# A change to a kernel

A Trainium2 kernel in Tile. Each change is traced through the code before it is run; then its result is given, and at the end why.

## The inputs

From the reference program:

~~~python
D_MODEL = 2048
BATCH = 1
SEQ = 256
DEPTH = 1
ATTN_WIDTH = D_MODEL // 2
ATTN_HEAD_DIM = 128
N_ATTN_HEADS = ATTN_WIDTH // ATTN_HEAD_DIM
SSM_WIDTH = D_MODEL - ATTN_WIDTH
SSM_HEAD_DIM = 64
N_SSM_HEADS = SSM_WIDTH // SSM_HEAD_DIM
N_SSM_GROUPS = 2
SSM_HEADS_PER_GROUP = N_SSM_HEADS // N_SSM_GROUPS
D_STATE = 128
SSM_CONV = 4
SSM_CHUNK = 256
SSM_CONV_CH = SSM_WIDTH + 2 * N_SSM_GROUPS * D_STATE
MOBA_BLOCK = 256
MOBA_TOPK = 3
MOBA_Q_CHUNK = 32
REL_BUCKETS = 32
REL_MAX_DIST = 128
FFN_DIM = 5632
FFN_CONV = 3
IN_COLS = 3 * ATTN_WIDTH + 2 * SSM_WIDTH + 2 * N_SSM_GROUPS * D_STATE + N_SSM_HEADS
EPS = 1e-6
kernel_name = 'hymba_moba_ssd_convffn_adaln'
_drawn_inputs = setup_inputs
def setup_inputs(seed: int = 0) -> dict:
    key = jax.random.key(seed)
    ks = jax.random.split(key, 24)
    f32 = jnp.float32
    nrm = lambda k, shape, sc: jax.random.normal(k, shape, f32) * sc
    dt0 = jnp.exp(jax.random.uniform(ks[10], (DEPTH, N_SSM_HEADS), f32)
                  * (math.log(0.1) - math.log(0.001)) + math.log(0.001))
    return {
        'x': nrm(ks[0], (BATCH, SEQ, D_MODEL), 1.0),
        'c': nrm(ks[1], (BATCH, D_MODEL), 1.0),
        'w_ada': nrm(ks[2], (DEPTH, D_MODEL, 6 * D_MODEL), 0.5 * D_MODEL ** -0.5),
        'b_ada': nrm(ks[3], (DEPTH, 6 * D_MODEL), 0.01),
        'norm_mix_g': 1.0 + nrm(ks[4], (DEPTH, D_MODEL), 0.05),
        'w_in': nrm(ks[5], (DEPTH, D_MODEL, IN_COLS), D_MODEL ** -0.5),
        'rel_bias': nrm(ks[6], (REL_BUCKETS, N_ATTN_HEADS), 0.2),
        'attn_norm_g': 1.0 + nrm(ks[7], (DEPTH, ATTN_WIDTH), 0.05),
        'conv_ssm_w': nrm(ks[8], (DEPTH, SSM_CONV, SSM_CONV_CH), SSM_CONV ** -0.5),
        'conv_ssm_b': nrm(ks[9], (DEPTH, SSM_CONV_CH), 0.01),
        'dt_bias': dt0 + jnp.log(-jnp.expm1(-dt0)),
        'a_log': jnp.log(jax.random.uniform(ks[11], (DEPTH, N_SSM_HEADS), f32, 1.0, 16.0)),
        'd_skip': 1.0 + nrm(ks[12], (DEPTH, N_SSM_HEADS), 0.1),
        'ssm_norm_g': 1.0 + nrm(ks[13], (DEPTH, SSM_WIDTH), 0.05),
        'w_out': nrm(ks[14], (DEPTH, ATTN_WIDTH + SSM_WIDTH, D_MODEL), (ATTN_WIDTH + SSM_WIDTH) ** -0.5),
        'norm_ffn_g': 1.0 + nrm(ks[15], (DEPTH, D_MODEL), 0.05),
        'w_up': nrm(ks[16], (DEPTH, D_MODEL, 2 * FFN_DIM), D_MODEL ** -0.5),
        'conv_ffn_w': nrm(ks[17], (DEPTH, FFN_CONV, 2 * FFN_DIM), FFN_CONV ** -0.5),
        'conv_ffn_b': nrm(ks[18], (DEPTH, 2 * FFN_DIM), 0.01),
        'w_down': nrm(ks[19], (DEPTH, FFN_DIM, D_MODEL), FFN_DIM ** -0.5),
        'final_norm_g': 1.0 + nrm(ks[20], (D_MODEL,), 0.05),
    }
def setup_inputs(seed=0):
    import zlib
    import numpy as np
    out = dict(_drawn_inputs(seed))
    spreads = {}
    factors = {'b_ada': 3.818,
     'norm_mix_g': 3.261,
     'rel_bias': 2.914,
     'attn_norm_g': 5.412,
     'conv_ssm_b': 21.467,
     'd_skip': 111.785,
     'ssm_norm_g': 4.974,
     'norm_ffn_g': 3.674,
     'conv_ffn_b': 8.0}
    for name, (base, spread) in spreads.items():
        noise = np.random.default_rng([zlib.crc32(name.encode()), seed]).standard_normal(out[name].shape)
        drawn = base * np.exp(spread * noise) if base else spread * noise
        out[name] = __import__('jax').numpy.asarray(drawn.astype(out[name].dtype))
    for name, factor in factors.items():
        out[name] = (out[name] * factor).astype(out[name].dtype)
    return out
~~~

## The kernel

This version passes the check below.

~~~python
import math
from contextlib import ExitStack
import numpy as np
import concourse.bass as bass
import concourse.tile as tile
from concourse import mybir
from concourse._compat import with_exitstack
F32 = mybir.dt.float32
F32R = mybir.dt.float32r
AF = mybir.ActivationFunctionType
ALU = mybir.AluOpType
AX = mybir.AxisListType
P = 128
D = 2048
T = 256
KT = D // P
NH = 8
NSH = 16
FF = 5632
EPS = 1e-6
NHALF = 22
WU = 2080
HU = 1056
WSA = 2
NACC = 3
GX = 2
HP = 200
HPS = ('S0', 'S1', 'S2', 'T1', 'T2', 'N', 'NG', 'an', 'cb', 'dt')
NLEAD = 2
GROUPS = ([[2 * g, 16 + 2 * g, 2 * g + 1, 17 + 2 * g] for g in range(8)]
          + [[32 + 4 * g + i for i in range(4)] for g in range(4)]
          + [[48 + 2 * g, 64 + 2 * g, 49 + 2 * g, 65 + 2 * g] for g in range(8)]
          + [[80 + 4 * g + i for i in range(4)] for g in range(4)])
ON_PE = {2, 6, 9, 10, 11, 12, 13, 14, 16}
HEADS = [(h, 8 + h) for h in range(8)]
XS = [(24 + 2 * i, 25 + 2 * i) for i in range(4)]
BC = [(40, 41), (42, 43)]
ZP = [(32 + 2 * i, 33 + 2 * i) for i in range(4)]
def _r(a, b):
    return tuple(range(a, b))
CHUNKS = {"V": (0, 2, 4, 8, 12, 16), "Q": (0, 2, 4, 8, 12, 16), "B": (0, 4, 8, 12, 16), "Z": (0, 4, 8, 12, 16)}
PAIRS = {"Q": HEADS, "B": BC + XS, "Z": ZP}
def token(name):
    f, r = name[0], name[1:]
    if f in CHUNKS and "." in r:
        c, u = (int(n) for n in r.split("."))
        kts = _r(*CHUNKS[f][c:c + 2])
        n = len(kts)
        if f == "V":
            return "V", kts[2 * u:2 * u + 2], kts
        n = 8 // n
        return "W", tuple((p, kts) for p in PAIRS[f][u * n:u * n + n])
    f, *r = name.split(".")
    return (f,) + tuple(int(n) for n in r)
ORDER = """
late ada.0.0 ada.0.1 ada.0.2 H.0 ada.0.3 H.1 V0.0 Q0.0 ada.1.0 ada.1.1 ada.1.2 Q0.1 ada.1.3 H.2 H.3 ada.2.0 Q1.0
B0.2 ada.2.1 V1.0 Q1.1 ada.2.2 B0.0 ada.2.3 B0.1 ada.3.0 ada.3.1 ada.3.2 H.4 Z0.1 ada.3.3 H.5 H.6 Z0.0 H.7 V2.0
ada.4.0 V2.1 ada.4.1 Q2.0 Q2.3 ada.4.2 Q2.2 B1.1 ada.4.3 Q2.1 Z1.1 ada.5.0 B1.0 ada.5.1 Z1.0 H.9 ada.5.2 B1.2
ada.5.3 H.10 H.8 H.11 ada.6.0 ada.6.1 Q3.0 ada.6.2 V3.0 V3.1 Q3.2 Q3.1 ada.6.3 Q3.3 ada.7.0 B2.1 B2.0 ada.7.1
B2.2 ada.7.2 H.12 Z2.0 ada.7.3 H.14 open Z2.1 ada.8.0 ada.8.1 S0.0 H.13 H.15 S0.1 V4.0 ada.8.2 V4.1 ada.8.3 Q4.0
ada.9.0 Q4.1 S1.0 S0.2 S1.1 ada.9.1 S0.3 S2.0 S1.2 S0.4 ada.9.2 Q4.2 S1.3 S2.1 ada.9.3 B3.0 S0.5 S1.4 S2.2 S0.6
S1.5 S2.3 S0.7 ada.10.0 S2.4 ada.10.1 Q4.3 S1.6 dt S1.7 S2.5 ada.10.2 B3.1 ada.10.3 B3.2 ada.11.0 ada.11.1 S2.6
Z3.0 CS.0.8 S2.7 an ada.11.2 CS.8.12 Z3.1 cb.0 cb.1 ZS T1.0 T1.1 ada.11.3 O.0.0 ada.12.0 T2.0 T1.2 N.0 T2.1
ada.12.1 T1.3 O.0.1 ada.12.2 T2.2 N.1 N.2 T1.4 T2.3 N.3 O.0.2 ada.12.3 NG.0 T1.5 T2.4 O.0.3 N.4 T1.6 ada.13.0
T2.5 O.0.4 N.5 T1.7 ada.13.1 ada.13.2 O.0.5 T2.6 T2.7 N.6 O.0.6 ada.13.3 O.0.7 ada.14.0 N.7 ada.14.1 NG.1 close2
O.1.0 O.1.1 ada.14.2 O.1.2 ada.14.3 O.1.3 ada.15.0 O.1.4 ada.15.1 ada.15.2 O.1.5 O.1.6 ada.15.3 O.1.7
"""
PLAN = [token(n) for n in ORDER.split()]
CV = {}
_o = 0
for _n, _w in (("b_ada", 96), ("g_mix", 16), ("g_ffn", 16), ("g_fin", 16), ("g_attn", 8), ("g_ssm", 8),
               ("dskip", 8), ("cs_w", 48), ("cs_b", 12), ("cf_w", 264), ("cf_b", 88), ("dt_b", 16), ("a_log", 16)):
    CV[_n] = _o
    _o += _w
NV = _o
@with_exitstack
def hymba_layer(ctx, tc, xT, c_row, cT, w_ada, vecs, consts, relb, onehot, w_vdt, w_in, w_out, w_up1, w_up, w_dn, outT):
    nc = tc.nc
    dve, act, pool, pe = nc.vector, nc.scalar, nc.gpsimd, nc.tensor
    def mkpool(name, bufs=1, **kw):
        return ctx.enter_context(tc.tile_pool(name=name, bufs=bufs, **kw))
    cp = mkpool("const")
    wsp = mkpool("ws", 3)
    mkpool("pad0").tile([P, 16], F32, name="pad0")
    whp = mkpool("wh", 4)
    wlp = mkpool("wl", 4)
    mkpool("pad1").tile([P, 16], F32, name="pad1")
    tp = mkpool("tmp", 2)
    xp = mkpool("xres")
    psp = mkpool("psum", 5, space=bass.MemoryType.PSUM)
    dp = mkpool("dram", 1, space=bass.MemoryType.DRAM)
    mixctx = ExitStack()
    mp = mixctx.enter_context(tc.tile_pool(name="mix", bufs=1))
    actx = ExitStack()
    m2ctx = ExitStack()
    wsa = actx.enter_context(tc.tile_pool(name="wsa", bufs=WSA))
    wst = {"i": 0, "p": wsa, "pat": [0] * 3 + [1] * WSA}
    def ws_tile(name):
        p = wst["pat"][wst["i"] % len(wst["pat"])]
        wst["i"] += 1
        if p:
            return wst["p"].tile([P, WU], F32, tag="wsa", name=name)
        return wsp.tile([P, WU], F32, tag="ws", name=name)
    def acc_tile(name):
        return psp.tile([P, 512], F32, tag="acc", name=name, bufs=NACC)
    def aux_tile(name):
        return psp.tile([P, 512], F32, tag="aux", name=name, bufs=7 - NACC)
    def tmp(name, n=T, tag="t256", bufs=4, dt=F32):
        return tp.tile([P, n], dt, tag=tag, name=name, bufs=bufs)
    def mtmp(name, n, tag, bufs, dt=F32):
        return box["mt"].tile([P, n], dt, tag=tag, name=name, bufs=bufs)
    vec = cp.tile([P, NV], F32, name="vec")
    con = cp.tile([P, 640], F32, name="con")
    rb = cp.tile([33, NH], F32, name="rb")
    cb = cp.tile([P, D], F32, name="cb")
    ones = cp.tile([P, P], F32, name="ones")
    ct = cp.tile([P, KT], F32, name="ct")
    c32 = cp.tile([P, KT, 32], F32, name="c32")
    mod = cp.tile([P, 96], F32, name="mod")
    par = cp.tile([P, 96], F32, name="par")
    eps_t = cp.tile([P, 1], F32, name="eps_t")
    scr = cp.tile([P, 1], F32, name="scr")
    x = xp.tile([P, KT, T], F32, name="x")
    pool.memset(c32, 0.0)
    pool.memset(ones, 1.0)
    pool.memset(eps_t, EPS)
    crow = ws_tile("crow")
    nc.sync.dma_start(crow[0:1, 0:D], c_row)
    nc.sync.dma_start(ct, cT)
    for i in range(4):
        nc.sync.dma_start(x[:, 4 * i:4 * i + 4, :], xT[:, 4 * i:4 * i + 4, :])
    a00 = ws_tile("ada0_0")
    nc.sync.dma_start(a00[:, :D], w_ada[0])
    nc.sync.dma_start(vec[:, 0:112], vecs[:, 0:112])
    late = {}
    def late_loads():
        nc.sync.dma_start(vec[:, 112:NV], vecs[:, 112:NV])
        nc.sync.dma_start(con, consts)
        nc.sync.dma_start(rb, relb)
        late["oh"] = wsa.tile([P, 384], F32, tag="oh", name="oh")
        nc.sync.dma_start(late["oh"][0:33, 0:384], onehot)
    ident = con[:, 0:128]
    um = con[:, 256:512]
    flip = con[:, 512:640]
    tri_r = cp.tile([P, P], F32R, name="tri_r")
    ones_r = cp.tile([P, P], F32R, name="ones_r")
    act.activation(c32[:, :, 0], ct, AF.Silu)
    sqs = mp.tile([P, 3, 1024], F32, tag="cxs", name="sqs1")
    tot = sqs[:, 0, :]
    for i in range(4):
        sq = sqs[:, (0, 1, 2, 1)[i], :]
        act.activation(sq, x[:, 4 * i:4 * i + 4, :].rearrange("p k t -> p (k t)"), AF.Square)
        if i in (1, 2):
            dve.tensor_add(tot, tot, sq)
    dve.tensor_add(tot[:, 0:512], tot[:, 0:512], tot[:, 512:1024])
    for i in range(4):
        cps = aux_tile(f"cps{i}")
        pe.matmul(cps, ones[0:1, :], crow[0:1, i * 512:(i + 1) * 512], start=True, stop=True)
        act.activation(cb[:, i * 512:(i + 1) * 512], cps, AF.Silu)
    def V(name, i, n=1):
        return vec[:, CV[name] + i:CV[name] + i + n]
    ada_ps = {}
    def ada_load(g, i):
        ws = ws_tile(f"ada{g}_{i}")
        nc.sync.dma_start(ws[:, :D], w_ada[4 * g + i])
        return ws
    ada_pre = {(0, 0): a00}
    def ada_unit(g, i):
        ws = ada_pre.pop((g, i)) if (g, i) in ada_pre else ada_load(g, i)
        if g not in ON_PE:
            j = GROUPS[g][i]
            dve.scalar_tensor_tensor(ws[:, :D], ws[:, :D], 1.0, cb, op0=ALU.mult, op1=ALU.mult,
                                     accum_out=mod[:, j:j + 1])
            return
        if i == 0:
            ada_ps[g] = psp.tile([P, 512], F32, tag="ada", name=f"adp{g}", bufs=1)
        ps = ada_ps[g]
        for k in range(4):
            pe.matmul(ps[32 * k:32 * k + 32, :], c32[:, 4 * i + k, :], ws[:, k * 512:(k + 1) * 512],
                      start=i == 0, stop=i == 3)
        if i == 3:
            row = tmp(f"row{g}", 512, "row", 1)
            act.copy(row, ps)
            pc = aux_tile(f"adc{g}")
            for k in range(4):
                pe.matmul(pc[:, k:k + 1], row[:, k * P:(k + 1) * P], ones[:, 0:1], start=True, stop=True)
            t = GROUPS[g]
            if t[0] + 1 == t[1]:
                dve.tensor_copy(mod[:, t[0]:t[0] + 4], pc[:, 0:4])
            else:
                dve.tensor_copy(mod[:, t[0]:t[0] + 2], pc[:, 0:4:2])
                dve.tensor_copy(mod[:, t[1]:t[1] + 2], pc[:, 1:4:2])
    def ada_params(c0, k0, n, g):
        a, b = c0 * 16 + k0, (c0 + 1) * 16 + k0
        dve.tensor_add(par[:, a:a + n], mod[:, a:a + n], V("b_ada", a, n))
        dve.tensor_add(par[:, b:b + n], mod[:, b:b + n], V("b_ada", b, n))
        dve.scalar_tensor_tensor(par[:, b:b + n], par[:, b:b + n], 1.0, V(g, k0, n), op0=ALU.add, op1=ALU.mult)
    ada_next = [[8, 0]]
    def ada_some(n, last=24):
        for _ in range(n):
            g, i = ada_next[0]
            if g < last:
                ada_unit(g, i)
                ada_next[0] = [g, i + 1] if i < 3 else [g + 1, 0]
    preloaded = []
    def load_unit(src, n, name):
        ws = ws_tile("s_" + name)
        nc.sync.dma_start(ws[:, :n], src)
        return ws
    def hi_lo_part(ws, o, m, name):
        wh = whp.tile([P, HU], F32R, tag="wh", name=f"h{o}_" + name)
        wl = wlp.tile([P, HU], F32R, tag="wl", name=f"l{o}_" + name)
        act.copy(wh[:, :m], ws[:, o:o + m])
        dve.tensor_sub(wl[:, :m], ws[:, o:o + m], wh[:, :m].bitcast(F32))
        return wh, wl
    def get_unit(src, n, name):
        return preloaded.pop(0) if preloaded else load_unit(src, n, name)
    def weight_unit(src, n, name, hw=1024):
        ws = get_unit(src, n, name)
        parts = [hi_lo_part(ws, o, min(hw, n - o), name) for o in range(0, n, hw)]
        def block(i):
            wh, wl = parts[i * P // hw]
            j = i * P % hw
            return wh[:, j:j + P], wl[:, j:j + P]
        return parts, block
    def mm3(o, whs, wls, a, first, last):
        pe.matmul(o, whs, a[:, 0:T], start=first, stop=False)
        pe.matmul(o, whs, a[:, T:2 * T], start=False, stop=False)
        pe.matmul(o, wls, a[:, 0:T], start=False, stop=last)
    def gemm_pair(acc, unit, b0, acts, npair=2):
        blk = unit[1]
        n = len(acts)
        for w in range(npair):
            o = acc[:, w * T:(w + 1) * T]
            for i, a in enumerate(acts):
                mm3(o, *blk(b0 + w * n + i), a, i == 0, i == n - 1)
    def gemm_part(o, unit, acts, first, last):
        blk = unit[1]
        n = len(acts)
        for i, a in enumerate(acts):
            mm3(o, *blk(i), a, first and i == 0, last and i == n - 1)
    def rstd_of(ps, n, name):
        std = tmp("std_" + name, tag="std", bufs=1)
        act.activation(std, ps, AF.Sqrt, bias=eps_t, scale=1.0 / n)
        rs = tmp("rs_" + name, tag="rstd", bufs=2)
        dve.reciprocal(rs, std)
        return rs
    def sqrt_ready(dep):
        act.activation(scr, dep, AF.Sqrt, bias=eps_t, scale=0.0)
    def hilo(dst, t):
        act.copy(dst[:, 0:T], t)
        dve.tensor_sub(dst[:, T:2 * T], t, dst[:, 0:T].bitcast(F32))
    def ada_norm(dst, kt, rs, a, s, name):
        t = tmp("h_" + name)
        dve.scalar_tensor_tensor(t, x[:, kt, :], a, rs, op0=ALU.mult, op1=ALU.mult)
        act.activation(dst[:, 0:T], t, AF.Identity, bias=s)
        dve.scalar_tensor_tensor(dst[:, T:2 * T], t, s, dst[:, 0:T].bitcast(F32), op0=ALU.add, op1=ALU.subtract)
    hT = [mp.tile([P, n, 512], F32R, tag=f"hT{i}", name=f"hT{i}") for i, n in enumerate((8, 6, 2))]
    def hx(k):
        i = (k >= 8) + (k >= 14)
        return hT[i][:, k - (0, 8, 14)[i], :]
    cats = {}
    qk = [mp.tile([P, 512], F32, tag=f"qk{h}", name=f"qk{h}") for h in range(NH)]
    vdt = mp.tile([P, 2, 1040], F32, tag="vdt", name="vdt")
    sz = mp.tile([P, NH, T], F32, tag="sz", name="sz")
    box = {"W": 0}
    VS = ((0, 352), (352, 352), (704, 336))
    vacc = {}
    def v_unit(kts, chunk):
        c = chunk[0]
        first, last = kts[0] == c, kts[-1] == chunk[-1]
        if first:
            vacc[c] = [[(acc_tile if tt * 3 + i < NACC else aux_tile)(f"va{c}_{tt}_{i}") for i in range(3)] for tt in range(2)]
        va = vacc[c]
        o = kts[0] % 2 * 1040
        vw, _ = weight_unit(w_vdt[kts[0] // 2][:, o:o + 1040 * len(kts)], 1040 * len(kts), f"v{kts[0]}", 1040)
        for kk, kt in enumerate(kts):
            wh, wl = vw[kk]
            f, l = first and kk == 0, last and kk == len(kts) - 1
            for tt in range(2):
                hi = hx(kt)[:, tt * P:tt * P + P]
                lo = hx(kt)[:, T + tt * P:T + tt * P + P]
                for st in range(3):
                    for i, (o, n) in enumerate(VS):
                        s = slice(o, o + n)
                        pe.matmul(va[tt][i][:, :n], lo if st == 2 else hi, (wl if st == 1 else wh)[:, s],
                                  start=f and st == 0, stop=l and st == 2)
        if last:
            for tt in range(2):
                for i, (o, n) in enumerate(VS):
                    d = vdt[:, tt, o:o + n]
                    if c == 0:
                        act.copy(d, va[tt][i][:, :n])
                    else:
                        dve.tensor_add(d, d, va[tt][i][:, :n])
    def conv_pair(src, c0):
        for e in range(2):
            i = c0 + e
            u = src[:, e * T:(e + 1) * T]
            o = cxs[:, i, :]
            w = lambda k: V("cs_w", i * 4 + k)
            act.activation(o, u, AF.Identity, scale=w(3), bias=V("cs_b", i))
            for d in (1, 2, 3):
                dve.scalar_tensor_tensor(o[:, d:], u[:, :T - d], w(3 - d), o[:, d:], op0=ALU.mult, op1=ALU.add)
    def silu_cxs(a, b):
        act.activation(cxs[:, a:b, :], cxs[:, a:b, :], AF.Silu)
    def silu_sz():
        act.activation(sz, sz, AF.Silu)
    def finish_pair(pair, kts, acc):
        c = pair[0]
        if c < 8:
            d = qk[c]
            if kts[0] == 0:
                act.copy(d, acc)
            else:
                dve.tensor_add(d, d, acc)
        elif 32 <= c < 40:
            d = sz[:, c - 32:c - 30, :].rearrange("p a t -> p (a t)")
            if kts[0] == 0:
                act.copy(d, acc)
            else:
                dve.tensor_add(d, d, acc)
        else:
            i = c - 24 if c < 32 else c - 32
            d = cxs[:, i:i + 2, :].rearrange("p a t -> p (a t)")
            if kts[0] == 0:
                act.copy(d, acc)
            elif kts[-1] < KT - 1:
                dve.tensor_add(d, d, acc)
            else:
                u = mtmp(f"u{i}", 512, "u", 1)
                dve.tensor_add(u, d, acc)
                conv_pair(u, i)
    def w_unit(entries):
        u = weight_unit(w_in[box["W"]], 2048, f"w{box['W']}")
        box["W"] += 1
        b = 0
        for pair, kts in entries:
            acc = acc_tile(f"wa{pair[0]}_{kts[0]}")
            gemm_pair(acc, u, b, [hx(k) for k in kts], len(pair))
            b += len(pair) * len(kts)
            finish_pair(pair, kts, acc)
    def bias_table():
        frp = aux_tile("frp")
        pe.matmul(frp[0:NH, 0:384], rb, late["oh"][0:33, 0:384], start=True, stop=True)
        fr = wsa.tile([P, 384], F32, tag="fr", name="fr")
        dve.tensor_copy(fr[0:NH, 0:384], frp[0:NH, 0:384])
        frd = dp.tile([NH, 384], F32, name="frd")
        act.dma_start(frd, fr[0:NH, 0:384])
        dve.tensor_copy(tri_r, con[:, 128:256])
        dve.tensor_copy(ones_r, ones)
        box["frd"] = frd
    ISQ = 1.0 / math.sqrt(P)
    st = {}
    cat = {}
    def attn_s0(h):
        rev = mtmp(f"rev{h}", 256, "rev", 2)
        act.dma_start(rev, bass.AP(tensor=box["frd"].tensor, offset=box["frd"].offset + h * 384, ap=[[1, P], [1, 256]]))
        bp = aux_tile(f"bp{h}")
        pe.matmul(bp[:, 0:256], flip, rev, start=True, stop=True)
        bias = mtmp(f"bias{h}", 256, "bias", 2)
        act.copy(bias, bp[:, 0:256])
        st["b", h] = bias
    def attn_s1(h):
        bias = st["b", h]
        s = aux_tile(f"s{h}")
        q, k = qk[h][:, 0:T], qk[h][:, T:2 * T]
        pe.matmul(s[:, 0:256], q[:, 128:256], k, start=True, stop=True)
        pe.matmul(s[:, 256:384], q[:, 0:128], k[:, 0:128], start=True, stop=True)
        p = mtmp(f"p{h}", 384, "p", 3)
        dve.scalar_tensor_tensor(p[:, 0:256], s[:, 0:256], ISQ, bias, op0=ALU.mult, op1=ALU.add)
        dve.scalar_tensor_tensor(p[:, 256:384], s[:, 256:384], ISQ, bias[:, 128:256], op0=ALU.mult, op1=ALU.add)
        mx = mtmp(f"mx{h}", 2, "mx", 3)
        dve.tensor_reduce(mx[:, 0:1], p[:, 0:256], axis=AX.X, op=ALU.max, negate=True)
        dve.tensor_reduce(mx[:, 1:2], p[:, 256:384], axis=AX.X, op=ALU.max, negate=True)
        sm = mtmp(f"sm{h}", 2, "sm", 3)
        act.activation(p[:, 0:256], p[:, 0:256], AF.Exp, bias=mx[:, 0:1], accum_out=sm[:, 0:1])
        act.activation(p[:, 256:384], p[:, 256:384], AF.Exp, bias=mx[:, 1:2], accum_out=sm[:, 1:2])
        rc = mtmp(f"rc{h}", 2, "rc", 3)
        dve.reciprocal(rc, sm)
        act.activation(p[:, 0:256], p[:, 0:256], AF.Copy, scale=rc[:, 0:1])
        act.activation(p[:, 256:384], p[:, 256:384], AF.Copy, scale=rc[:, 1:2])
        st["p", h] = p
    def attn_s2(h):
        p = st["p", h]
        pt = aux_tile(f"pt{h}")
        pe.transpose(pt[:, 0:128], p[:, 256:384], ident)
        pe.transpose(pt[:, 128:256], p[:, 0:128], ident)
        pe.transpose(pt[:, 256:384], p[:, 128:256], ident)
        pts = mtmp(f"pts{h}", 384, "pts", 2)
        act.copy(pts, pt[:, 0:384])
        o = aux_tile(f"o{h}")
        pe.matmul(o[:, 0:256], vdt[:, 0, h * P:(h + 1) * P], pts[:, 0:256], start=True, stop=False)
        pe.matmul(o[:, 128:256], vdt[:, 1, h * P:(h + 1) * P], pts[:, 256:384], start=False, stop=True)
        cat[h] = mp.tile([P, 512], F32R, tag=f"qk{h}", name=f"cat{h}")
        t = tmp(f"at{h}")
        act.activation(t, o[:, 0:256], AF.Copy, scale=V("g_attn", h))
        sq = tmp(f"sqa{h}", tag="psq", bufs=2)
        act.activation(sq, o[:, 0:256], AF.Square)
        hilo(cat[h], t)
        if h == 0:
            dve.tensor_copy(box["sqa"], sq)
        else:
            dve.tensor_add(box["sqa"], box["sqa"], sq)
    def attn_norm():
        ps = aux_tile("rsa")
        pe.matmul(ps[:, 0:T], ones, box["sqa"], start=True, stop=True)
        box["rsa"] = rstd_of(ps[:, 0:T], 1024, "attn")
    dts = cp.tile([P, 2, NSH], F32, name="dts")
    ah = cp.tile([P, 2, NSH], F32R, name="ah")
    al = cp.tile([P, 2, NSH], F32R, name="al")
    def dt_chain():
        n = 2 * NSH
        f = lambda t: t.rearrange("p (a b) -> p a b", a=2)
        v = mtmp("dt_v", n, "dt0", 1)
        for tt in range(2):
            dve.tensor_add(v[:, tt * NSH:(tt + 1) * NSH], vdt[:, tt, 1024:1040], V("dt_b", 0, NSH))
        y = mtmp("dt_y", n, "dt1", 1)
        dve.scalar_tensor_tensor(y, v, -1.0, v, op0=ALU.mult, op1=ALU.max)
        act.activation(y, y, AF.Exp, scale=-1.0)
        q = mtmp("dt_q", n, "dt2", 1)
        dve.tensor_scalar(q, y, 2.0, None, op0=ALU.add)
        dve.reciprocal(q, q)
        s = mtmp("dt_s", n, "dt3", 1)
        dve.tensor_mul(s, y, q)
        s2 = mtmp("dt_s2", n, "dt4", 1)
        dve.tensor_mul(s2, s, s)
        r = mtmp("dt_r", n, "dt5", 1)
        dve.tensor_scalar(r, s2, 2.0 / 17, 2.0 / 15, op0=ALU.mult, op1=ALU.add)
        for m in (13, 11, 9, 7, 5, 3, 1):
            dve.tensor_mul(r, r, s2)
            dve.tensor_scalar(r, r, 2.0 / m, None, op0=ALU.add)
        dve.tensor_mul(r, r, s)
        dve.scalar_tensor_tensor(dts.rearrange("p a b -> p (a b)"), v, 0.0, r, op0=ALU.max, op1=ALU.add)
        ea = mtmp("dt_ea", NSH, "dt6", 1)
        act.activation(ea, V("a_log", 0, NSH), AF.Exp)
        a = mtmp("dt_a", n, "dt7", 1)
        for tt in range(2):
            dve.scalar_tensor_tensor(a[:, tt * NSH:(tt + 1) * NSH], dts[:, tt, :], -1.0, ea, op0=ALU.mult, op1=ALU.mult)
        dve.tensor_copy(ah, f(a))
        dve.tensor_sub(al, f(a), ah.bitcast(F32))
    def cb_group(g):
        ps = aux_tile(f"cb{g}")
        b, c = cxs[:, 8 + g, :], cxs[:, 10 + g, :]
        pe.matmul(ps[:, 0:256], b[:, 0:128], c, start=True, stop=True)
        pe.matmul(ps[:, 256:384], b[:, 128:256], c[:, 128:256], start=True, stop=True)
        dve.tensor_mul(box["cbm"][:, g, 0:256], ps[:, 0:256], um)
        dve.tensor_mul(box["cbm"][:, g, 256:384], ps[:, 256:384], um[:, 0:128])
    def xdt_ct(i):
        ps = aux_tile(f"xt{i}")
        for tt in range(2):
            pe.transpose(ps[:, tt * P:(tt + 1) * P], cxs[:, i, tt * P:(tt + 1) * P], ident)
        for tt in range(2):
            dve.tensor_mul(box["xdt"][:, tt, i * P:(i + 1) * P].rearrange("p (h c) -> p h c", h=2),
                           ps[:, tt * P:(tt + 1) * P].rearrange("p (h c) -> p h c", h=2),
                           dts[:, tt, 2 * i:2 * i + 2].unsqueeze(2).to_broadcast([P, 2, 64]))
    def ssd_s1(j):
        g = j // 4
        am = []
        for nm, a in (("h", ah), ("l", al)):
            r = box["am"][:, j % 2, 768 * (nm == "l"):768 * (nm == "l") + 768]
            m0, m1 = r[:, 0:512], r[:, 512:768]
            for e in range(2):
                h = 2 * j + e
                if nm == "h":
                    act.activation(m0[:, e * 256:(e + 1) * 256], um, AF.Copy, scale=a[:, 0, h:h + 1].bitcast(F32))
                    act.activation(m1[:, e * 128:(e + 1) * 128], um[:, 0:128], AF.Copy, scale=a[:, 1, h:h + 1].bitcast(F32))
                else:
                    dve.tensor_scalar(m0[:, e * 256:(e + 1) * 256], um, a[:, 0, h:h + 1].bitcast(F32), None, op0=ALU.mult)
                    dve.tensor_scalar(m1[:, e * 128:(e + 1) * 128], um[:, 0:128], a[:, 1, h:h + 1].bitcast(F32), None, op0=ALU.mult)
            am.append((m0, m1))
        s0 = aux_tile(f"sg0_{j}")
        s1 = aux_tile(f"sg1_{j}")
        up = s0.rearrange("p (h l) -> p h l", h=2)[:, :, 128:256]
        pe.matmul(s0, tri_r, am[0][0], start=True, stop=False)
        pe.matmul(s0, tri_r, am[1][0], start=False, stop=False)
        pe.matmul(up, ones_r, am[0][1].rearrange("p (h l) -> p h l", h=2), start=False, stop=False)
        pe.matmul(up, ones_r, am[1][1].rearrange("p (h l) -> p h l", h=2), start=False, stop=True)
        pe.matmul(s1[:, 0:256], tri_r, am[0][1], start=True, stop=False)
        pe.matmul(s1[:, 0:256], tri_r, am[1][1], start=False, stop=True)
        L = mtmp(f"L{j}", 768, "L", 2)
        L3 = L.rearrange("p (h l) -> p h l", h=2)
        act.activation(L3[:, :, 0:256], s0.rearrange("p (h l) -> p h l", h=2), AF.Exp)
        act.activation(L3[:, :, 256:384], s1[:, 0:256].rearrange("p (h l) -> p h l", h=2), AF.Exp)
        dve.tensor_mul(L3, L3, box["cbm"][:, g, :].unsqueeze(1).to_broadcast([P, 2, 384]))
        st["L", j] = L3
    def ssd_s2(j):
        L3 = st["L", j]
        y = aux_tile(f"y{j}")
        xdt = box["xdt"]
        for e in range(2):
            h = 2 * j + e
            o = y[e * 64:(e + 1) * 64, :]
            pe.matmul(o[:, 0:256], xdt[:, 0, h * 64:(h + 1) * 64], L3[:, e, 0:256], start=True, stop=False)
            pe.matmul(o[:, 128:256], xdt[:, 1, h * 64:(h + 1) * 64], L3[:, e, 256:384], start=False, stop=True)
        dve.scalar_tensor_tensor(cxs[:, j, :], cxs[:, j, :], V("dskip", j), y[:, 0:256], op0=ALU.mult, op1=ALU.add)
    sqx = cp.tile([P, T], F32, name="sqx")
    def sq_acc(i, name):
        if i == 0:
            act.activation(sqx, x[:, i, :], AF.Square)
        else:
            sq = tmp(f"sq_{name}", tag="psq", bufs=2)
            act.activation(sq, x[:, i, :], AF.Square)
            if i < 14:
                dve.tensor_add(sqx, sqx, sq)
            else:
                late_sq.append(sq)
    late_sq = []
    def cats_alloc():
        c = mp.tile([P, 8, 512], F32R, tag="hT0", name="cats")
        for k in range(8):
            cats[k] = c[:, k, :]
    def stats():
        ps = aux_tile("ssx")
        pe.matmul(ps[:, 0:T], ones, sqx, start=True, stop=False)
        pe.matmul(ps[:, 0:T], ones, late_sq[0], start=False, stop=False)
        pe.matmul(ps[:, 0:T], ones, late_sq[1], start=False, stop=True)
        late_sq.clear()
        return rstd_of(ps[:, 0:T], D, "x")
    def ssm_gate(k):
        dve.tensor_mul(cxs[:, k, :], cxs[:, k, :], sz[:, k, :])
        sq = tmp(f"sqs{k}", tag="psq", bufs=2)
        act.activation(sq, cxs[:, k, :], AF.Square)
        if k % 4 == 0:
            dve.tensor_copy(box["sqa"], sq)
        else:
            dve.tensor_add(box["sqa"], box["sqa"], sq)
    def ssm_group(g):
        if g == 0:
            cats_alloc()
        ssg = aux_tile(f"ssg{g}")
        pe.matmul(ssg[:, 0:T], ones, box["sqa"], start=True, stop=True)
        rg = rstd_of(ssg[:, 0:T], 512, f"ssm{g}")
        for i in range(4):
            k = 4 * g + i
            t = tmp(f"sn{k}")
            dve.scalar_tensor_tensor(t, cxs[:, k, :], V("g_ssm", k), rg, op0=ALU.mult, op1=ALU.mult)
            hilo(cats[k], t)
    def close2():
        m2ctx.close()
        wst["p"] = mixctx.enter_context(tc.tile_pool(name="wsb", bufs=3))
        wst["pat"] = [0, 0, 0, 1, 1, 1]
    def out_pair(half, i):
        if half == 0 and i == 0:
            dve.tensor_add(par[:, 32:48], mod[:, 32:48], V("b_ada", 32, 16))
        u = weight_unit(w_out[8 * half + i], 2048, f"o{half}_{i}")
        acc = acc_tile(f"oa{half}_{i}")
        gemm_pair(acc, u, 0, [cat[k] if half == 0 else cats[k] for k in range(8)])
        for e in range(2):
            k = 2 * i + e
            o, gate = acc[:, e * T:(e + 1) * T], par[:, 32 + k:33 + k]
            if half == 0:
                if e == 0:
                    t = box["ot"][:, i % 2, :]
                act.activation(t[:, e * T:(e + 1) * T], o, AF.Copy, scale=gate)
                if e == 1:
                    t2 = t.rearrange("p (e t) -> p e t", e=2)
                    dve.tensor_mul(t2, t2, box["rsa"].unsqueeze(1).to_broadcast([P, 2, T]))
                    dve.tensor_add(x[:, k - 1:k + 1, :], x[:, k - 1:k + 1, :], t2)
            else:
                dve.scalar_tensor_tensor(x[:, k, :], o, gate, x[:, k, :], op0=ALU.mult, op1=ALU.add)
                sq_acc(k, f"o{k}")
                if k == 0:
                    sqrt_ready(sqx[:, 0:1])
    def open_mix():
        actx.close()
        wst["pat"] = [0]
        mp2 = m2ctx.enter_context(tc.tile_pool(name="mix2", bufs=1))
        box["mt"] = m2ctx.enter_context(tc.tile_pool(name="mixtmp", bufs=1))
        box["sqa"] = mp2.tile([P, T], F32, tag="sqa", name="sqa")
        box["cbm"] = mp2.tile([P, 2, 384], F32, tag="cbm", name="cbm")
    def ada_step(g, i):
        ada_unit(g, i)
        if g < 8:
            if g in ON_PE:
                if i == 3:
                    ada_params(0, 2 * g, 2, "g_mix")
            elif i % 2:
                ada_params(0, 2 * g + i // 2, 1, "g_mix")
        else:
            ada_next[0] = [g, i + 1] if i < 3 else [g + 1, 0]
    def h_step(kt):
        ada_norm(hx(kt), kt, box["rs1"], par[:, 16 + kt:17 + kt], par[:, kt:kt + 1], f"1_{kt}")
        if kt == 3:
            bias_table()
    def t1(i):
        if i == 0:
            box["am"] = mp.tile([P, 2, 1536], F32R, tag="hT1", name="am")
            box["ot"] = mp.tile([P, 2, 512], F32, tag="hT2", name="ot")
            box["xdt"] = mp.tile([P, 2, 1024], F32, tag="vdt", name="xdt")
        xdt_ct(i)
        ssd_s1(i)
    sqrt_ready(cb[:, D - 1:D])
    ss1 = aux_tile("ss1")
    for i in range(6):
        pe.matmul(ss1[:, 0:T], ones, (sqs[:, 1, i * T:i * T + T] if i < 4 else sqs[:, 0, (i - 4) * T:(i - 3) * T]),
                  start=i == 0, stop=i == 5)
    with tc.high_priority(offset=HP):
        box["rs1"] = rstd_of(ss1[:, 0:T], D, "ln1")
    ada_pre[0, 1] = ada_load(0, 1)
    preloaded.append(load_unit(w_vdt[0], 2080, "v0"))
    cxs = mp.tile([P, 12, T], F32, tag="cxs", name="cxs")
    steps = {"ada": ada_step, "H": h_step, "V": v_unit, "W": w_unit, "late": late_loads,
             "open": open_mix,
             "S0": attn_s0, "S1": attn_s1, "S2": attn_s2, "an": attn_norm, "dt": dt_chain, "cb": cb_group,
             "T1": t1, "CS": silu_cxs, "ZS": silu_sz, "T2": ssd_s2, "N": ssm_gate, "NG": ssm_group, "O": out_pair, "close2": close2}
    for it in PLAN:
        if it[0] in HPS:
            with tc.high_priority(offset=HP):
                steps[it[0]](*it[1:])
        else:
            steps[it[0]](*it[1:])
    for j in range(NLEAD):
        preloaded.append(load_unit(w_up1[j], 2048, f"u1_{j}"))
    for i in range(4):
        ada_pre[16, i] = ada_load(16, i)
    lead_ws = [preloaded.pop(0) for j in range(NLEAD)]
    lead_hl = [hi_lo_part(lead_ws[j], 0, 1024, f"u1_{j}") for j in range(NLEAD)]
    mixctx.close()
    wst["pat"] = [0]
    fp = mkpool("ffn")
    gp = mkpool("gT", NHALF + GX)
    h2 = fp.tile([P, KT, 512], F32R, name="h2")
    rs2 = stats()
    def h2_gen(a, b):
        ada_params(3, a, b - a, "g_ffn")
        for kt in range(a, b):
            ada_norm(h2[:, kt, :], kt, rs2, par[:, 64 + kt:65 + kt], par[:, 48 + kt:49 + kt], f"2_{kt}")
    hk = [h2[:, k, :] for k in range(KT)]
    def conv_ff(u, i, name):
        o = tmp("fo_" + name, tag="cv", bufs=3)
        w = lambda k: V("cf_w", i * 3 + k)
        act.activation(o, u, AF.Identity, scale=w(2), bias=V("cf_b", i))
        for d in (1, 2):
            dve.scalar_tensor_tensor(o[:, d:], u[:, :T - d], w(2 - d), o[:, d:], op0=ALU.mult, op1=ALU.add)
        return o
    def gate_up(j, us):
        g, v = (conv_ff(us[s], s * 44 + j, f"{j}_{s}") for s in range(2))
        act.activation(g, g, AF.Silu)
        dve.tensor_mul(v, g, v)
        gt = gp.tile([P, 512], F32R, tag="g", name=f"g{j}")
        hilo(gt, v)
        return gt
    d0 = fp.tile([P, KT, T], F32, name="d0")
    def resid_add(i, o, gate):
        dve.scalar_tensor_tensor(x[:, i, :], o, gate, x[:, i, :], op0=ALU.mult, op1=ALU.add)
    h2_gen(0, 8)
    parts = []
    ws, hl = lead_ws, lead_hl
    ada_some(4, 17)
    lead = [acc_tile(f"u1a{j}") for j in range(NLEAD)]
    for i in range(8):
        b = slice(i * P, i * P + P)
        for j in range(NLEAD):
            mm3(lead[j][:, 0:T], hl[j][0][:, b], hl[j][1][:, b], hk[i], i == 0, i == 7)
    for j in range(NLEAD):
        wh, wl = hi_lo_part(ws[j], 1024, 1024, f"u1_{j}")
        for i in range(8):
            b = slice(i * P, i * P + P)
            mm3(lead[j][:, T:2 * T], wh[:, b], wl[:, b], hk[i], i == 0, i == 7)
    for j in range(NHALF):
        if j < NLEAD:
            acc = lead[j]
        else:
            u = weight_unit(w_up1[j], 2048, f"u1_{j}")
            acc = acc_tile(f"u1a{j}")
            gemm_pair(acc, u, 0, hk[:8])
        part = gp.tile([P, 512], F32, tag="g", name=f"part{j}")
        act.copy(part, acc)
        parts.append(part)
        ada_some((16 * (j + 1)) // 18 - (16 * j) // 18, 20)
    ada_some(100, 20)
    h2_gen(8, 16)
    for half in range(2):
        gts = []
        for jj in range(NHALF):
            j = half * NHALF + jj
            if half == 0:
                w = weight_unit(w_up1[NHALF + j], 2048, f"u2_{j}")
                acc = acc_tile(f"u2a{j}")
                gemm_pair(acc, w, 0, hk[8:])
                dve.tensor_add(parts[j], parts[j], acc)
                us = [parts[j][:, s * T:(s + 1) * T] for s in range(2)]
            else:
                acc = acc_tile(f"ua{j}")
                us = [acc[:, s * T:(s + 1) * T] for s in range(2)]
                for s in range(2):
                    gemm_part(us[s], weight_unit(w_up[2 * jj + s], 2048, f"u{j}_{s}"), hk, True, True)
            gts.append(gate_up(j, us))
            if half == 1:
                ada_some(1)
        if half == 1:
            ada_some(100)
            dve.tensor_add(par[:, 80:96], mod[:, 80:96], V("b_ada", 80, 16))
        for i in range(KT):
            if half == 0 and i % 2:
                o = acc[:, T:2 * T]
            else:
                acc = acc_tile(f"da{half}_{i}")
                o = acc[:, 0:T]
            for q in range(2):
                w = weight_unit(w_dn[half, i, q], 11 * P, f"d{half}_{i}_{q}")
                gemm_part(o, w, gts[11 * q:11 * q + 11], q == 0, q == 1)
            if half == 0:
                if i % 2:
                    act.copy(d0[:, i - 1:i + 1, :].rearrange("p a t -> p (a t)"), acc)
            else:
                gate = par[:, 80 + i:81 + i]
                resid_add(i, d0[:, i, :], gate)
                resid_add(i, o, gate)
                sq_acc(i, f"d{i}")
                act.activation(x[:, i, :], x[:, i, :], AF.Copy, scale=V("g_fin", i))
                if i == 0:
                    sqrt_ready(sqx[:, 0:1])
    rs3 = stats()
    for a, b in ((0, 2), (2, 6), (6, 11), (11, 16)):
        o = x[:, a:b, :]
        dve.tensor_mul(o, o, rs3.unsqueeze(1).to_broadcast([P, b - a, T]))
        nc.sync.dma_start(outT[:, a:b, :], o)
def _rel_bucket(n):
    if n < 16:
        return n
    v = np.float32(math.log(128 / 16))
    return min(31, 16 + int(np.log(np.float32(n) / np.float32(16)) / v * np.float32(16)))
def _constants():
    con = np.zeros((P, 640), np.float32)
    i = np.arange(P)
    con[:, 0:128] = np.eye(P)
    con[:, 128:256] = i[:, None] > i[None, :]
    con[:, 512:640] = np.eye(P)[::-1]
    con[:, 256:512] = np.arange(T)[None, :] >= i[:, None]
    oh = np.zeros((33, 384), np.float32)
    for j in range(384):
        d = 255 - j
        oh[_rel_bucket(d) if d >= 0 else 32, j] = 1.0
    return con, oh
def _layout(a):
    f = np.ascontiguousarray
    con, oh = _constants()
    w_in = a["w_in"][0]
    blk = lambda w: w.reshape(w.shape[0] // P, P, w.shape[1] // P, P)
    col = lambda v, n: v.reshape(n, P).T
    vecs = np.concatenate([
        col(a["b_ada"][0], 96), col(a["norm_mix_g"][0], 16), col(a["norm_ffn_g"][0], 16), col(a["final_norm_g"], 16),
        col(a["attn_norm_g"][0], 8), col(a["ssm_norm_g"][0], 8), col(np.repeat(a["d_skip"][0], 64), 8),
        a["conv_ssm_w"][0].reshape(4, 12, P).transpose(2, 1, 0).reshape(P, 48), col(a["conv_ssm_b"][0], 12),
        a["conv_ffn_w"][0].reshape(3, 88, P).transpose(2, 1, 0).reshape(P, 264), col(a["conv_ffn_b"][0], 88),
        np.tile(a["dt_bias"][0][None], (P, 1)), np.tile(a["a_log"][0][None], (P, 1))], axis=1)
    vdt = np.concatenate([w_in[:, 2048:3072], w_in[:, 5632:5648]], axis=1)
    w_vdt = vdt.reshape(8, 2, P, 1040).transpose(0, 2, 1, 3).reshape(8, P, 2080)
    wb = blk(w_in[:, :5632])
    def unit(entries, w):
        return np.concatenate([w[list(kts), :, c, :].transpose(1, 0, 2).reshape(P, -1)
                               for pair, kts in entries for c in pair], axis=1)
    w_w = np.stack([unit(it[1], wb) for it in PLAN if it[0] == "W"])
    wa = a["w_ada"][0].reshape(KT, P, 96, P)
    ada = []
    for g, t in enumerate(GROUPS):
        for i in range(4):
            if g in ON_PE:
                ada.append(np.stack([wa[4 * i:4 * i + 4, :, c, :] for c in t], axis=2)
                           .transpose(1, 0, 2, 3).reshape(P, D))
            else:
                ada.append(wa[:, :, t[i], :].reshape(D, P).T)
    wo = blk(a["w_out"][0])
    w_out = np.stack([unit([((2 * i, 2 * i + 1), _r(8 * h, 8 * h + 8))], wo) for h in range(2) for i in range(8)])
    wu = blk(a["w_up"][0])
    w_up1 = np.stack([unit([((j, 44 + j), _r(8 * h, 8 * h + 8))], wu) for h in range(2) for j in range(NHALF)])
    w_up = np.stack([unit([((c,), _r(0, 16))], wu) for j in range(NHALF, 44) for c in (j, 44 + j)])
    w_dn = blk(a["w_down"][0]).reshape(2, 2, 11, P, 16, P).transpose(0, 4, 1, 3, 2, 5).reshape(2, 16, 2, P, 11 * P)
    return {
        "xT": f(a["x"][0].T.reshape(KT, P, T).transpose(1, 0, 2)),
        "c_row": f(a["c"]),
        "cT": f(a["c"][0].reshape(KT, P).T),
        "w_ada": np.stack(ada),
        "vecs": f(vecs), "consts": con,
        "relb": f(np.concatenate([a["rel_bias"], np.full((1, NH), -1e30, np.float32)], axis=0)),
        "onehot": oh, "w_vdt": f(w_vdt), "w_in": w_w, "w_out": w_out, "w_up1": w_up1,
        "w_up": w_up, "w_dn": f(w_dn),
    }
_ORDER = ("xT", "c_row", "cT", "w_ada", "vecs", "consts", "relb", "onehot", "w_vdt", "w_in", "w_out", "w_up1", "w_up", "w_dn")
def kernel(**inputs):
    import concourse.bacc as _bacc
    from concourse.bass_utils import run_bass_kernel_spmd as _run
    arrays = _layout({k: np.asarray(v) for k, v in inputs.items()})
    nc = _bacc.Bacc("TRN2", target_bir_lowering=False, num_devices=1)
    args = [nc.dram_tensor(n, arrays[n].shape, mybir.dt.from_np(arrays[n].dtype), kind="ExternalInput").ap() for n in _ORDER]
    out = nc.dram_tensor("outT", (P, KT, T), F32, kind="ExternalOutput").ap()
    with tile.TileContext(nc, schedule_with_timeline_sim=True) as tc:
        hymba_layer(tc, *args, out)
    r = _run(nc, [arrays], core_ids=[0])
    o = r.results[0]["outT"]
    return np.ascontiguousarray(o.transpose(2, 1, 0).reshape(1, T, D))
~~~

## The check

Each version is built for the chip and then run in the instruction-level simulator with its race detector on. The run must end, and the outputs must be finite and agree with the reference within bounds. A version can fail by a data race, a semaphore race, a deadlock, NaN or inf, wrong values, a read of memory that it has not written, or a refusal by the build. The simulator fills memory that was never written with NaN and refuses most reads of bytes that still belong to an earlier tile. Tile gives a tile its slot at its first write; tiles of one tag take their slots in the order in which the code first writes them, while other ready work may be reordered; a deadlock over slots is found when the kernel is built. The race detector takes semaphore waits and drains, with what follows from them, as order. Queue order serves between TensorE's matmuls and transposes, except in the row-tile case below; on another engine it does not order a compute instruction's write after an earlier compute instruction's read, whatever the distance. It also counts as data races, when nothing orders them, two engines on one PSUM bank and 32-partition quadrant, reads included; two matmuls from different row tiles of one tiling mode into one bank and quadrant; and two Pool instructions in which different Q7 cores both read or both write the same 16 partitions, the cores being counted from each operand's start partition. A wait on an engine's compute instruction covers its earlier compute instructions. Most reads of SBUF or PSUM bytes last written under another tensor's name are refused, padding included.

## Change 1, to the kernel above

~~~diff
--- before.py
+++ after.py
@@ -31,7 +31,8 @@
           + [[32 + 4 * g + i for i in range(4)] for g in range(4)]
           + [[48 + 2 * g, 64 + 2 * g, 49 + 2 * g, 65 + 2 * g] for g in range(8)]
           + [[80 + 4 * g + i for i in range(4)] for g in range(4)])
-ON_PE = {2, 6, 9, 10, 11, 12, 13, 14, 16}
+PE_BANKS = ((2,), (6,), (9, 10, 11), (12, 13, 14), (16,))
+ON_PE = {g: b for b in PE_BANKS for g in b}
 HEADS = [(h, 8 + h) for h in range(8)]
 XS = [(24 + 2 * i, 25 + 2 * i) for i in range(4)]
 BC = [(40, 41), (42, 43)]
@@ -115,7 +116,7 @@
     cb = cp.tile([P, D], F32, name="cb")
     ones = cp.tile([P, P], F32, name="ones")
     ct = cp.tile([P, KT], F32, name="ct")
-    c32 = cp.tile([P, KT, 32], F32, name="c32")
+    c32 = cp.tile([P, KT, 34], F32, name="c32")
     mod = cp.tile([P, 96], F32, name="mod")
     par = cp.tile([P, 96], F32, name="par")
     eps_t = cp.tile([P, 1], F32, name="eps_t")
@@ -141,10 +142,10 @@
         nc.sync.dma_start(late["oh"][0:33, 0:384], onehot)
     ident = con[:, 0:128]
     um = con[:, 256:512]
-    flip = con[:, 512:640]
+    row_of = con[:, 512:516]
     tri_r = cp.tile([P, P], F32R, name="tri_r")
     ones_r = cp.tile([P, P], F32R, name="ones_r")
-    act.activation(c32[:, :, 0], ct, AF.Silu)
+    act.activation(c32[:, :, 2], ct, AF.Silu)
     sqs = mp.tile([P, 3, 1024], F32, tag="cxs", name="sqs1")
     tot = sqs[:, 0, :]
     for i in range(4):
@@ -172,24 +173,29 @@
             dve.scalar_tensor_tensor(ws[:, :D], ws[:, :D], 1.0, cb, op0=ALU.mult, op1=ALU.mult,
                                      accum_out=mod[:, j:j + 1])
             return
-        if i == 0:
-            ada_ps[g] = psp.tile([P, 512], F32, tag="ada", name=f"adp{g}", bufs=1)
-        ps = ada_ps[g]
+        bank = ON_PE[g]
+        r, n = bank.index(g), len(bank)
+        first, last = r == 0 and i == 0, r == n - 1 and i == 3
+        if first:
+            ada_ps[bank] = psp.tile([P, 512], F32, tag="ada", name=f"adp{g}", bufs=1)
+        ps = ada_ps[bank]
         for k in range(4):
-            pe.matmul(ps[32 * k:32 * k + 32, :], c32[:, 4 * i + k, :], ws[:, k * 512:(k + 1) * 512],
-                      start=i == 0, stop=i == 3)
-        if i == 3:
+            pe.matmul(ps[32 * k:32 * k + 32, :], c32[:, 4 * i + k, 2 - r:34 - r], ws[:, k * 512:(k + 1) * 512],
+                      start=first, stop=last)
+        if last:
             row = tmp(f"row{g}", 512, "row", 1)
             act.copy(row, ps)
             pc = aux_tile(f"adc{g}")
             for k in range(4):
-                pe.matmul(pc[:, k:k + 1], row[:, k * P:(k + 1) * P], ones[:, 0:1], start=True, stop=True)
-            t = GROUPS[g]
-            if t[0] + 1 == t[1]:
-                dve.tensor_copy(mod[:, t[0]:t[0] + 4], pc[:, 0:4])
-            else:
-                dve.tensor_copy(mod[:, t[0]:t[0] + 2], pc[:, 0:4:2])
-                dve.tensor_copy(mod[:, t[1]:t[1] + 2], pc[:, 1:4:2])
+                pe.matmul(pc[:, k * n:(k + 1) * n], row[:, k * P:(k + 1) * P], row_of[:, 0:n], start=True, stop=True)
+            for q, gg in enumerate(bank):
+                t = GROUPS[gg]
+                m = pc[:, q:4 * n:n]
+                if t[0] + 1 == t[1]:
+                    dve.tensor_copy(mod[:, t[0]:t[0] + 4], m)
+                else:
+                    dve.tensor_copy(mod[:, t[0]:t[0] + 2], m[:, 0:4:2])
+                    dve.tensor_copy(mod[:, t[1]:t[1] + 2], m[:, 1:4:2])
     def ada_params(c0, k0, n, g):
         a, b = c0 * 16 + k0, (c0 + 1) * 16 + k0
         dve.tensor_add(par[:, a:a + n], mod[:, a:a + n], V("b_ada", a, n))
@@ -345,8 +351,8 @@
         pe.matmul(frp[0:NH, 0:384], rb, late["oh"][0:33, 0:384], start=True, stop=True)
         fr = wsa.tile([P, 384], F32, tag="fr", name="fr")
         dve.tensor_copy(fr[0:NH, 0:384], frp[0:NH, 0:384])
-        frd = dp.tile([NH, 384], F32, name="frd")
-        act.dma_start(frd, fr[0:NH, 0:384])
+        frd = dp.tile([NH, 23, 384], F32, name="frd")
+        act.dma_start(frd, fr[0:NH, 0:384].unsqueeze(1).to_broadcast([NH, 23, 384]))
         dve.tensor_copy(tri_r, con[:, 128:256])
         dve.tensor_copy(ones_r, ones)
         box["frd"] = frd
@@ -354,12 +360,9 @@
     st = {}
     cat = {}
     def attn_s0(h):
-        rev = mtmp(f"rev{h}", 256, "rev", 2)
-        act.dma_start(rev, bass.AP(tensor=box["frd"].tensor, offset=box["frd"].offset + h * 384, ap=[[1, P], [1, 256]]))
-        bp = aux_tile(f"bp{h}")
-        pe.matmul(bp[:, 0:256], flip, rev, start=True, stop=True)
-        bias = mtmp(f"bias{h}", 256, "bias", 2)
-        act.copy(bias, bp[:, 0:256])
+        bias = mtmp(f"bias{h}", 256, "bias", 4)
+        act.dma_start(bias, bass.AP(tensor=box["frd"].tensor, offset=box["frd"].offset + h * 23 * 384 + P - 1,
+                                    ap=[[368, 8], [383, 16], [1, 256]]))
         st["b", h] = bias
     def attn_s1(h):
         bias = st["b", h]
@@ -727,7 +730,7 @@
     i = np.arange(P)
     con[:, 0:128] = np.eye(P)
     con[:, 128:256] = i[:, None] > i[None, :]
-    con[:, 512:640] = np.eye(P)[::-1]
+    con[:, 512:544] = np.tile(np.eye(32), (4, 1))
     con[:, 256:512] = np.arange(T)[None, :] >= i[:, None]
     oh = np.zeros((33, 384), np.float32)
     for j in range(384):
~~~

### Trace

1. The diff, hunk by hunk.
   - `PE_BANKS`/`ON_PE`: the set becomes a dict from group to bank tuple; (9,10,11) and (12,13,14) share one "ada" PSUM tile each.
   - `c32`: last dim 32 to 34, in pool const.
   - `row_of = con[:, 512:516]` replaces `flip`; Silu goes to column 2 of `c32`.
   - `ada_unit`: start/stop cover a bank, the stationary slice is `2 - r:34 - r`, and `pc` gets n columns per k with strided copies into `mod`.
   - `frd`: [8,384] to [8,23,384], written from a broadcast source.
   - `attn_s0`: DMA straight into `bias` (4 bufs); `rev` (2 bufs), `bp` and the flip matmul are gone.
   - `_constants`: columns 512:544 hold four stacked 32x32 identities.

2. Stationary slices. r=0 takes columns 2..33, with the Silu column at position 0. r=1 takes 1..32, position 1. r=2 takes 0..31, position 2. Each is 32 wide and inside 34. `pool.memset(c32, 0.0)` writes all 34 columns before the activation overwrites column 2, so nothing is unwritten. fp32 element alignment holds at every offset. Output row 32k+r receives group r, and the other rows receive added zeros.

3. Do start flags spoil another group? For bank (9,10,11), `first` is true only at g=9, i=0, for k=0..3, each k writing its own quadrant `ps[32*k:32*k+32]`. The Trainium skill's PSUM page says `first_mm` clears the whole bank on the written quadrants only, so k=1 does not clear k=0's bits. Middle trip g=10, i=0: start=False, bits set on all 512 columns, so it adds: row 32k+0 gains zero, row 32k+1 gains group 10. Last: g=11, i=3, stop. All 128 rows are written, so `act.copy(row, ps)` reads no NaN. Every matmul has K=128, so the row tile is the same and only column tiles differ; TensorE order serves. This closes.

4. Reduction. `row_of[p,q]` is 1 where p%32==q. For n=3, k=2: `pc[:, 6:9]` = row[:, 256:384].T @ row_of[:, 0:3], summing rows q, 32+q, 64+q, 96+q. These are the four K partial sums of group q. For n=1 it picks rows 0, 32, 64, 96, the only nonzero ones, so it equals the old sum with ones. The copy for q=2, n=3 takes 2:12:3, that is 2,5,8,11, four elements; q=0 gives 0,3,6,9. `m[:, 0:4:2]` gives k=0,2 and `m[:, 1:4:2]` gives k=1,3. For GROUPS[12]=[48,64,49,65], k=0,2 go to mod 48,49 and k=1,3 to 64,65. Correct. Each `pc` matmul restarts the bank's bits, but none of the four accumulates, so their data stays.

5. Is `con` written before `row_of` is read? The slice is only a view. `late` is PLAN's first step and loads `con` whole; the first reader is at ada.2.3. `flip` has no remaining user, since the matmul in `attn_s0` is removed. Host side: `np.tile(np.eye(32), (4, 1))` is (128,32) and fits 512:544.

6. Are the delayed `mod` columns read too early? Groups 9..11 supply mod 36..47 only at ada.11.3. Their reader is `out_pair(0,0)`, `par[:, 32:48]`; ORDER has `ada.11.3 O.0.0`. Groups 12..14 are ready at ada.14.3; the reader is `h2_gen(0, 8)` after the PLAN, needing 48..55 and 64..71 from groups 12..15. Group 16 is its own bank and finishes in `ada_some(4, 17)`, before `h2_gen(8, 16)`. Groups 2 and 6 stay single, so `ada_params` at i==3 sees them. `_layout` tests only membership, which a dict answers.

7. Slots of tag "ada", bufs=1: banks are opened in order 2, 6, 9, 12, 16, and each finishes before the next opens in code order. The longer hold between ada.9.0 and ada.11.3 blocks no other tag. Each intermediate unit still frees its ws tile after its four matmuls. No cycle.

8. Bias addresses. The old value was bias[p,c] = rev[127-p,c] = fr[h,127-p+c]. The new partition is p=16a+b, reading flat 127+368a+383b+c = 384(a+b) + 127-16a-b+c. Column 127-p+c runs from 0 (p=127, c=0) to 382 (p=0, c=255), so there is no row wrap. Copy index a+b is at most 7+15=22, inside 23. First: a=b=c=0 gives 127, row 0. Middle: a=3, b=5 gives row 8, column 74. Last: a=7, b=15, c=255 gives row 22, column 255. Head offset h*23*384 matches the tile. Values equal the old ones, -1e30 included.

9. DMA legality. The write has a source repeating in a step-0 middle dim on 8 SBUF partitions; partition movement is in dim 0 only, and the skill's DMA page lets a source repeat. The destination names every element once. The read has destination [128,256] and source [8,16,256]: both 32768 elements in the same order, three source dims, last dim contiguous. Does the builder demand equal shapes? No printed line decides this; element counts agree. It remains a risk of refusal. Descriptors: 128 rows of 1 KiB, far below 65,535.

10. Order of the DRAM write and read. `bias_table` writes `frd` through act; `attn_s0` reads through `frd.tensor`, and every address lies inside the tile written. The skill says two DMAs of one queue are unordered, so a semaphore wait is needed; Tile's access history on that tensor supplies it. The `fr` source is in `wsa`, closed by `open_mix`; its release depends on the DMA reader.

11. Bias slots, 4. The order is S0.0 S0.1 S1.0 S0.2 S1.1 S0.3 S1.2 S0.4. bias4 reuses bias0's slot after S1.0's DVE reads, which come earlier in code; likewise bias7 after S1.3. No cycle, and reuse is waited on.

12. Space, in bytes, rounded to 32.
    - const: 2464+2560+32+8192+512+64+2176+384+384+64+1024+384+1024 = 19264.
    - ws 24960, pads 128, wh and wl 33792, tmp 14336, x 16384: running total 108864.
    - mix: 12288+16384+12288+4096+16384+8320+8192 = 77952, giving 186816.
    - First phase, wsa: 16640+3072+3072 gives 209600.
    - mix2 4096; mixtmp: u 2048, bias 4096, p 4608, mx/sm/rc 288, pts 3072, dt 960, L 6144 = 21216. Total 212128.
    - wsb phase: 211776. FFN: 207168.
    
    Against 208 KiB = 212992, the peak leaves 864. rev's two slots pay for bias's two, so growth is only c32's 128. It fits by the stated size.

13. Weighing. Banks, row selection, delayed `mod` readers and the diagonal address all work out. The riskiest new access is the three-dim read into `bias`: its addresses close on `ap=[[368, 8], [383, 16], [1, 256]]` with 23 copies. What is left is the shape difference at the builder and the thin space margin. The forecast is a pass.

Verdict before the run: it passes the check (chance of passing: 83 in 100).

### Result

The version passed the check. It also gave the right result on a Trainium2 chip.

## Why change 1 passed

A near version was refused by the build:

~~~text
ValueError: Not enough space for pool "mixtmp" with 20.71875 kb per partition, max_allocated=0 in MemoryType.SB. There was 19.53125 kb per partition left
  Pool allocated at kernel.py:572
  line 793, in kernel: hymba_layer(tc, *args, out)
~~~

From that version to this one:

~~~diff
--- before.py
+++ after.py
@@ -117,5 +117,5 @@
     ones = cp.tile([P, P], F32, name="ones")
     ct = cp.tile([P, KT], F32, name="ct")
-    c32 = cp.tile([P, KT, 64], F32, name="c32")
+    c32 = cp.tile([P, KT, 34], F32, name="c32")
     mod = cp.tile([P, 96], F32, name="mod")
     par = cp.tile([P, 96], F32, name="par")
@@ -146,5 +146,5 @@
     tri_r = cp.tile([P, P], F32R, name="tri_r")
     ones_r = cp.tile([P, P], F32R, name="ones_r")
-    act.activation(c32[:, :, 31], ct, AF.Silu)
+    act.activation(c32[:, :, 2], ct, AF.Silu)
     sqs = mp.tile([P, 3, 1024], F32, tag="cxs", name="sqs1")
     tot = sqs[:, 0, :]
@@ -181,5 +181,5 @@
         ps = ada_ps[bank]
         for k in range(4):
-            pe.matmul(ps[32 * k:32 * k + 32, :], c32[:, 4 * i + k, 31 - r:63 - r], ws[:, k * 512:(k + 1) * 512],
+            pe.matmul(ps[32 * k:32 * k + 32, :], c32[:, 4 * i + k, 2 - r:34 - r], ws[:, k * 512:(k + 1) * 512],
                       start=first, stop=last)
         if last:
@@ -352,6 +352,6 @@
         fr = wsa.tile([P, 384], F32, tag="fr", name="fr")
         dve.tensor_copy(fr[0:NH, 0:384], frp[0:NH, 0:384])
-        frd = dp.tile([NH, 384], F32, name="frd")
-        act.dma_start(frd, fr[0:NH, 0:384])
+        frd = dp.tile([NH, 23, 384], F32, name="frd")
+        act.dma_start(frd, fr[0:NH, 0:384].unsqueeze(1).to_broadcast([NH, 23, 384]))
         dve.tensor_copy(tri_r, con[:, 128:256])
         dve.tensor_copy(ones_r, ones)
@@ -362,6 +362,6 @@
     def attn_s0(h):
         bias = mtmp(f"bias{h}", 256, "bias", 4)
-        act.dma_start(bias, bass.AP(tensor=box["frd"].tensor, offset=box["frd"].offset + h * 384 + P - 1,
-                                    ap=[[-1, P], [1, 256]]))
+        act.dma_start(bias, bass.AP(tensor=box["frd"].tensor, offset=box["frd"].offset + h * 23 * 384 + P - 1,
+                                    ap=[[368, 8], [383, 16], [1, 256]]))
         st["b", h] = bias
     def attn_s1(h):
~~~

The easiest break was space in SBUF, a build-time limit. Widening the padded stationary `c32` costs 16 * 4 = 64 bytes per partition for each extra column. The three group positions need only 32 + 2 columns, so `c32 = cp.tile([P, KT, 34], F32, name="c32")` takes 2176 bytes, 128 more than before; the slice `2 - r:34 - r` for r = 0, 1, 2 stays inside 34. The two added `bias` buffers are paid for by the removed `rev` pair.

The near version used 64 columns, with `31 - r:63 - r`: 4096 bytes, 1920 more. Its message gives `mixtmp` 20.71875 kb, 21216 bytes, against 19.53125 kb left, 20000 bytes: 1216 short. Taking back 1920 leaves 704 bytes free. The pool that failed, `mixtmp`, is only the last one opened at the tight point; its own size is the same in both versions. The deciding rule, that a pool must fit in what is left, is from the message.

Values hold because the Silu column lands on row r of each 32-row tile, other rows gain zeros, and `row_of` picks row q of each quadrant.

The trace in hindsight. The forecast was right. Step 12 decided it: `mixtmp` at 21216 bytes equals the message exactly, and the growth of 128 is right. One figure there is false: "the peak leaves 864". The message's 20000 bytes left, plus 1920, minus 21216, gives 704; the 160 bytes between are not explained by any printed line. Steps 2 to 4 close the bank sharing and row selection, step 6 the later `mod` readers, and step 8 the diagonal address. Step 9 left open whether the builder accepts a [128,256] destination with a [8,16,256] source; the result settles that it does, and the chip run gave right values.

To carry over. When a resident tile is padded so that slices can shift, count the bytes per partition of the padding at the fullest pool phase and pad only by the largest shift used.
